# A change to a kernel

A Trainium2 kernel in Tile for eight cores. Each change is traced through the code before it is run; then its result is given, and at the end why.

## The inputs

From the reference program:

~~~python
D_MODEL = 1024
BATCH = 1
SEQ = 2048
DEPTH = 1
N_MIXERS = 2
POOL_EXPAND = 2
D_POOL = POOL_EXPAND * D_MODEL
POOL_WINDOWS = (2, 4, 8, 16)
N_POOL_GROUPS = len(POOL_WINDOWS)
POOL_GROUP = D_POOL // N_POOL_GROUPS
HEAD_DIM = 64
N_HEADS = D_MODEL // HEAD_DIM
N_KV = 4
HPG = N_HEADS // N_KV
D_ATT = N_HEADS * HEAD_DIM
D_KV = N_KV * HEAD_DIM
N_BRANCH = 3
CMP_BLOCK = 32
CMP_STRIDE = 16
CMP_HIDDEN = 4 * HEAD_DIM
SEL_BLOCK = 64
SEL_TOPN = 8
WINDOW = 256
Q_BLOCK = 64
NSA_SPLITS = (D_ATT, D_KV, D_KV, D_KV, D_KV, D_KV, D_KV, D_ATT, N_BRANCH * N_HEADS)
NSA_VALUE_SLOTS = (2, 4, 6)
D_NSA_IN = sum(NSA_SPLITS)
N_POOL_LAYERS = (DEPTH + N_MIXERS - 1) // N_MIXERS
N_NSA_LAYERS = DEPTH // N_MIXERS
DN_ALPHA = (2.0 * DEPTH) ** 0.25
DN_BETA = (8.0 * DEPTH) ** -0.25
LN_EPS = 1e-5
NEG_INF = -1e30
FORCE_SCORE = 1e9
kernel_name = 'hybrid_pool_nsa_deepnorm'
_drawn_inputs = setup_float32
def setup_float32(seed: int = 0) -> dict:
    key = jax.random.key(0)
    k = jax.random.split(key, 16)
    nA, nB = N_POOL_LAYERS, N_NSA_LAYERS
    def nrm(kk, shape, scale):
        return jax.random.normal(kk, shape, jnp.float32) * scale
    pool_col = jnp.asarray(np.concatenate([np.full(D_POOL, DN_BETA), np.ones(D_POOL)]), dtype=jnp.float32)
    nsa_col = jnp.asarray(np.concatenate([np.full(n, DN_BETA if s in NSA_VALUE_SLOTS else 1.0)
                                          for s, n in enumerate(NSA_SPLITS)]), dtype=jnp.float32)
    return {
        'x': nrm(k[0], (BATCH, SEQ, D_MODEL), 1.0),
        'ln_g': 1.0 + nrm(k[1], (DEPTH, D_MODEL), 0.02),
        'ln_b': nrm(k[2], (DEPTH, D_MODEL), 0.02),
        'pool_w_in': nrm(k[3], (nA, D_MODEL, 2 * D_POOL), D_MODEL ** -0.5) * pool_col,
        'pool_w_grp': nrm(k[4], (nA, N_POOL_GROUPS, POOL_GROUP, POOL_GROUP), POOL_GROUP ** -0.5),
        'pool_scale': 1.0 + nrm(k[5], (nA, D_POOL), 0.02),
        'pool_w_out': nrm(k[6], (nA, D_POOL, D_MODEL), D_POOL ** -0.5 * DN_BETA),
        'nsa_w_in': nrm(k[7], (nB, D_MODEL, D_NSA_IN), D_MODEL ** -0.5) * nsa_col,
        'nsa_cmp_pos_k': nrm(k[8], (nB, CMP_BLOCK, HEAD_DIM), 0.02),
        'nsa_cmp_w1_k': nrm(k[9], (nB, CMP_BLOCK * HEAD_DIM, CMP_HIDDEN), (CMP_BLOCK * HEAD_DIM) ** -0.5),
        'nsa_cmp_w2_k': nrm(k[10], (nB, CMP_HIDDEN, HEAD_DIM), CMP_HIDDEN ** -0.5),
        'nsa_cmp_pos_v': nrm(k[11], (nB, CMP_BLOCK, HEAD_DIM), 0.02),
        'nsa_cmp_w1_v': nrm(k[12], (nB, CMP_BLOCK * HEAD_DIM, CMP_HIDDEN), (CMP_BLOCK * HEAD_DIM) ** -0.5),
        'nsa_cmp_w2_v': nrm(k[13], (nB, CMP_HIDDEN, HEAD_DIM), CMP_HIDDEN ** -0.5),
        'nsa_w_out': nrm(k[14], (nB, D_ATT, D_MODEL), D_ATT ** -0.5 * DN_BETA),
    }
def setup_float32(seed=0):
    import zlib
    import numpy as np
    out = dict(_drawn_inputs(seed))
    spreads = {}
    factors = {'ln_b': 2.781, 'pool_scale': 8.0}
    for name, (base, spread) in spreads.items():
        noise = np.random.default_rng([zlib.crc32(name.encode()), seed]).standard_normal(out[name].shape)
        drawn = base * np.exp(spread * noise) if base else spread * noise
        out[name] = __import__('jax').numpy.asarray(drawn.astype(out[name].dtype))
    for name, factor in factors.items():
        out[name] = (out[name] * factor).astype(out[name].dtype)
    return out
def setup_inputs():
    return {k: jnp.asarray(v).astype(jnp.bfloat16) for k, v in setup_float32(0).items()}
~~~

## The kernel

This version passes the check below.

~~~python
import numpy as np
import concourse.bass as bass
from concourse import mybir
from concourse.libnrt import PhysicalAddress, get_dma_mask_from_physical
from concourse.masks import make_identity
from concourse.replica_groups import logical_to_physical_core_id
BF = mybir.dt.bfloat16
F32 = mybir.dt.float32
ALU = mybir.AluOpType
AF = mybir.ActivationFunctionType
ET = mybir.EngineType
S, D, DP, NG = 2048, 1024, 2048, 4
WINS = (2, 4, 8, 16)
ALPHA = 2.0 ** 0.25 * 1.0
EPS = 1e-5
GROUPS = [list(range(8))]
def input_shard_spec():
    return {"pool_w_grp": (None, ("core_a", "core_b"), None, None)}
def core_table():
    t = np.zeros((8, 72), np.float32)
    for r in range(8):
        t[r, 0] = 0.0 if r == 0 else 1.0
        t[r, 1] = 1.0 / WINS[r // 2]
        for g, w in enumerate(WINS):
            for j in range(16):
                t[r, 8 + g * 16 + j] = w / min(r * 256 + j + 1, w)
    return t
def rank0_of(arm):
    base = arm.logical - arm.logical % 8
    return base
def kernel(tc, ins, outs):
    nc = tc.nc
    x, win, wgrp = ins["x"], ins["pool_w_in"], ins["pool_w_grp"]
    wout, scale_in = ins["pool_w_out"], ins["pool_scale"]
    ln_g, ln_b = ins["ln_g"], ins["ln_b"]
    out = outs[0]
    alpha = 2.0 ** 0.25
    table = nc.inline_tensor(core_table(), name="core_table")
    with tc.sbuf_pool(name="const", bufs=1) as cp, tc.psum_pool(name="acc", bufs=4) as ps, tc.psum_pool(
        name="yps", bufs=1
    ) as yps:
        ident = cp.tile([128, 128], BF, name="ident")
        make_identity(nc, ident[:])
        epsT = cp.tile([128, 1], F32, name="epsT")
        nc.vector.memset(epsT[:], EPS)
        tab = cp.tile([128, 72], F32, name="tab")
        xn = cp.tile([128, 2, D], BF, name="xn")
        xh = cp.tile([16, D], BF, name="xh")
        xT = cp.tile([128, 8, 272], BF, name="xT")
        xp = cp.tile([128, NG, 8, 256], BF, name="xp")
        sz = cp.tile([128, 16, 256], BF, name="sz")
        gT = cp.tile([128, 16, 256], BF, name="gT")
        wo = cp.tile([128, 16, D], BF, name="wo")
        gB = cp.tile([128, D], BF, name="gB")
        bB = cp.tile([128, D], BF, name="bB")
        scn = cp.tile([16, 128], BF, name="scn")
        scT = cp.tile([128, 16], F32, name="scT")
        wcm = cp.tile([128, 4, 512], BF, name="wcm")
        wca = cp.tile([128, 8, 4 * 512], BF, name="wca")
        r32 = cp.tile([128, D], F32, name="r32")
        yb = cp.tile([128, 2, D], BF, name="yb")
        st = cp.tile([128, 2, 2, 6], F32, name="st")
        mv = cp.tile([128, 2, 2], F32, name="mv")
        rs = cp.tile([128, 2, 2], F32, name="rs")
        pid = nc.sync.partition_id()
        pida = nc.scalar.partition_id()
        with tc.sbuf_pool(name="early", bufs=1) as ep:
            wz = ep.tile([128, 4, 8, 512], BF, name="wz")
            wu = ep.tile([128, 4, 512], BF, name="wu")
            wuT = ep.tile([128, 4, 4, 128], BF, name="wuT")
            wg = ep.tile([128, 4, 512], BF, name="wg")
            sA = ep.tile([128, 8, 272], BF, name="sA")
            sB = ep.tile([128, 8, 272], BF, name="sB")
            xw = ep.tile([128, 8, 272], BF, name="xw")
            kh, grp = pid % 2, pid // 2
            nc.sync.dma_start(
                out=wu[:],
                in_=win[0, bass.ds(kh * 512, 512), bass.ds(grp * 512, 512)].rearrange("(a p) c -> p a c", p=128),
            )
            nc.scalar.dma_start(
                out=xn[:], in_=x[0, bass.ds(pida * 256, 256), :].rearrange("(a p) c -> p a c", p=128)
            )
            nc.sync.dma_start(out=wg[:], in_=wgrp[0, 0].rearrange("(a p) c -> p a c", p=128))
            nc.scalar.dma_start(out=xh[:], in_=x[0, bass.ds(((pida + 7) % 8) * 256 + 240, 16), :])
            nc.scalar.dma_start(out=tab[:], in_=table[bass.ds(pida, 1), :].broadcast_to([128, 72]))
            for b in range(4):
                nc.sync.dma_start(
                    out=wz[:, b],
                    in_=win[0, :, DP + b * 512 : DP + (b + 1) * 512].rearrange("(a p) c -> p a c", p=128),
                )
            nc.gpsimd.dma_start(out=scn[:], in_=scale_in[0].rearrange("(a p) -> a p", p=128))
            nc.gpsimd.dma_start(out=gB[:], in_=ln_g[0:1, :].broadcast_to([128, D]))
            nc.gpsimd.dma_start(out=bB[:], in_=ln_b[0:1, :].broadcast_to([128, D]))
            for a in range(4):
                pt = ps.tile([128, 4, 128], BF, name="pt", tag="acc")
                for c in range(4):
                    nc.tensor.transpose(pt[:, c], wu[:, a, c * 128 : (c + 1) * 128], ident[:])
                nc.vector.tensor_copy(wuT[:, :, a, :], pt[:])
            for tt in range(2):
                for h in range(2):
                    pt = ps.tile([128, 4, 128], BF, name="ptx", tag="acc")
                    for c in range(4):
                        k = h * 4 + c
                        nc.tensor.transpose(pt[:, c], xn[:, tt, k * 128 : (k + 1) * 128], ident[:])
                    nc.scalar.copy(xT[:, h * 4 : h * 4 + 4, 16 + tt * 128 : 16 + (tt + 1) * 128], pt[:])
            pth = ps.tile([128, 8, 16], BF, name="pth", tag="acc")
            for k in range(8):
                nc.tensor.transpose(pth[:, k], xh[:, k * 128 : (k + 1) * 128], ident[:16, :16])
            nc.vector.tensor_scalar(
                out=xT[:, :, 0:16], in0=pth[:], scalar1=tab[:, 0:1], scalar2=None, op0=ALU.mult
            )
            psc = ps.tile([128, 16], BF, name="psc", tag="acc")
            nc.tensor.transpose(psc[:], scn[:], ident[:16, :16])
            nc.vector.tensor_copy(scT[:], psc[:])
            for a in range(4):
                pw = ps.tile([128, 512], F32, name="pw", tag="acc")
                for c in range(4):
                    nc.tensor.matmul(pw[:], wuT[:, c, a, :], wg[:, c, :], start=(c == 0), stop=(c == 3))
                nc.scalar.activation(wcm[:, a, :], pw[:], AF.Copy, scale=tab[:, 1:2])
            with tc.collective(replica_groups=GROUPS, shared_outs=[wca[:]], sems=1) as cc:
                inc = cc.remote_dma_broadcast_einops(
                    wca[:], wcm[:].rearrange("p a c -> p (a c)"), remote_sem=cc.sems[0], repeat="R p f -> S p R f"
                )
                cc.wait_inc(cc.sems[0], inc, acquire=[wca[:]])
            for q in range(4):
                nc.sync.dma_start(
                    out=wo[:, q * 4 : q * 4 + 4],
                    in_=wout[0, q * 512 : (q + 1) * 512, :].rearrange("(a p) c -> p a c", p=128),
                )
            for c2 in range(8):
                pz = ps.tile([128, 2, 256], F32, name="pz", tag="acc")
                for i in range(2):
                    c = c2 * 2 + i
                    for k in range(8):
                        nc.tensor.matmul(
                            pz[:, i],
                            wz[:, c // 4, k, (c % 4) * 128 : (c % 4 + 1) * 128],
                            xT[:, k, 16:272],
                            start=(k == 0),
                            stop=(k == 7),
                        )
                nc.scalar.activation(sz[:, c2 * 2 : c2 * 2 + 2], pz[:], AF.Silu)
            prev, lo = xT, 0
            for g, w in enumerate(WINS):
                cur = sA if g % 2 == 0 else sB
                hw = w // 2
                nlo = lo + hw
                nc.vector.tensor_tensor(
                    out=cur[:, :, nlo:272], in0=prev[:, :, nlo:272], in1=prev[:, :, nlo - hw : 272 - hw], op=ALU.add
                )
                nc.vector.tensor_scalar(
                    out=xw[:, :, 16:272], in0=xT[:, :, 16:272], scalar1=float(w), scalar2=None, op0=ALU.mult
                )
                nc.vector.tensor_tensor(
                    out=xp[:, g, :, 16:256], in0=cur[:, :, 32:272], in1=xw[:, :, 32:272], op=ALU.subtract
                )
                fix = cp.tile([128, 8, 16], F32, name="fix", bufs=2)
                nc.vector.tensor_tensor(
                    out=fix[:],
                    in0=cur[:, :, 16:32],
                    in1=tab[:, 8 + g * 16 : 24 + g * 16].unsqueeze(1).broadcast_to([128, 8, 16]),
                    op=ALU.mult,
                )
                nc.vector.tensor_tensor(
                    out=xp[:, g, :, 0:16], in0=fix[:], in1=xw[:, :, 16:32], op=ALU.subtract
                )
                prev, lo = cur, nlo
        with tc.sbuf_pool(name="late", bufs=1) as lp:
            rbuf = [lp.tile([128, 8, D], BF, name=f"rbuf{t}") for t in range(2)]
            for c2 in range(8):
                pm = ps.tile([128, 2, 256], F32, name="pm", tag="acc")
                for i in range(2):
                    c = c2 * 2 + i
                    g, dc = c // 4, c % 4
                    for k in range(8):
                        off = (k % 4) * 512 + dc * 128
                        nc.tensor.matmul(
                            pm[:, i],
                            wca[:, 2 * g + k // 4, off : off + 128],
                            xp[:, g, k, :],
                            start=(k == 0),
                            stop=(k == 7),
                        )
                for i in range(2):
                    c = c2 * 2 + i
                    nc.vector.scalar_tensor_tensor(
                        out=gT[:, c],
                        in0=pm[:, i],
                        scalar=scT[:, c : c + 1],
                        in1=sz[:, c],
                        op0=ALU.mult,
                        op1=ALU.mult,
                    )
            with tc.collective(replica_groups=GROUPS, shared_outs=[rbuf[0][:], rbuf[1][:]], sems=2) as cc:
                for tt in range(2):
                    for h in range(2):
                        py = yps.tile([128, 512], F32, name=f"py{tt}{h}")
                        sl = slice(h * 512, (h + 1) * 512)
                        for c in range(16):
                            nc.tensor.matmul(
                                py[:],
                                gT[:, c, tt * 128 : (tt + 1) * 128],
                                wo[:, c, sl],
                                start=(c == 0),
                                stop=(c == 15),
                            )
                        nc.vector.scalar_tensor_tensor(
                            out=r32[:, sl], in0=xn[:, tt, sl], scalar=alpha, in1=py[:], op0=ALU.mult, op1=ALU.add
                        )
                        nc.vector.bn_stats(st[:, tt, h], r32[:, sl])
                    nc.vector.bn_aggr(mv[:, tt], st[:, tt])
                    nc.scalar.activation(rs[:, tt, 1:2], mv[:, tt, 1:2], AF.Sqrt, bias=epsT[:])
                    nc.vector.reciprocal(rs[:, tt, 0:1], rs[:, tt, 1:2])
                    for h in range(2):
                        sl = slice(h * 512, (h + 1) * 512)
                        nc.vector.tensor_scalar(
                            out=r32[:, sl],
                            in0=r32[:, sl],
                            scalar1=mv[:, tt, 0:1],
                            scalar2=rs[:, tt, 0:1],
                            op0=ALU.subtract,
                            op1=ALU.mult,
                        )
                        nc.vector.tensor_tensor(out=r32[:, sl], in0=r32[:, sl], in1=gB[:, sl], op=ALU.mult)
                        nc.vector.tensor_tensor(out=yb[:, tt, sl], in0=r32[:, sl], in1=bB[:, sl], op=ALU.add)
                    for arm in tc.SwitchCoreId([ET.Pool, ET.SP]):
                        rank = arm.logical % 8
                        dst_phys = logical_to_physical_core_id(arm.logical - rank, arm.node_id_4) % 128
                        mask = get_dma_mask_from_physical(arm.pa.phys % 128, dst_phys)
                        if rank == 0:
                            cc.wait_entry_barrier(synchronizes=[rbuf[tt][:]])
                            total = 0
                            for r in range(1, 8):
                                src = logical_to_physical_core_id(arm.logical + r, arm.node_id_4) % 128
                                total += bin(get_dma_mask_from_physical(src, dst_phys)).count("1")
                            cc.wait_inc(cc.sems[tt], total, acquire=[rbuf[tt][:]])
                            nc.sync.dma_start(out=out[0, tt * 128 : tt * 128 + 128, :], in_=yb[:, tt])
                            nc.sync.dma_start(
                                out=out[0].rearrange("(r t p) c -> p r t c", t=2, p=128)[:, 1:8, tt],
                                in_=rbuf[tt][:, 1:8],
                            )
                        else:
                            pa = PhysicalAddress.from_phys(dst_phys)
                            cc.remote_dma(
                                rbuf[tt][:, rank],
                                yb[:, tt],
                                remote_sem=cc.sems[tt],
                                pid=pa.pnc,
                                routing_id=pa.rid,
                                dma_engine_mask=mask,
                            )
~~~

## The check

Each version is built for the chip and then run in the instruction-level simulator with its race detector on. The run must end, and the outputs must be finite and agree with the reference within bounds. A version can fail by a data race, a semaphore race, a deadlock, NaN or inf, wrong values, a read of memory that it has not written, or a refusal by the build. The simulator fills memory that was never written with NaN and refuses most reads of bytes that still belong to an earlier tile. Tile gives a tile its slot at its first write; tiles of one tag take their slots in the order in which the code first writes them, while other ready work may be reordered; a deadlock over slots is found when the kernel is built.

## Change 1, to the kernel above

~~~diff
--- before.py
+++ after.py
@@ -11,8 +11,9 @@
 ET = mybir.EngineType
 S, D, DP, NG = 2048, 1024, 2048, 4
 WINS = (2, 4, 8, 16)
-ALPHA = 2.0 ** 0.25 * 1.0
+ALPHA = 2.0 ** 0.25
 EPS = 1e-5
+ORDER = (1, 2, 4, 5, 3, 6, 7)
 GROUPS = [list(range(8))]
 def input_shard_spec():
     return {"pool_w_grp": (None, ("core_a", "core_b"), None, None)}
@@ -25,121 +26,144 @@
             for j in range(16):
                 t[r, 8 + g * 16 + j] = w / min(r * 256 + j + 1, w)
     return t
-def rank0_of(arm):
-    base = arm.logical - arm.logical % 8
-    return base
 def kernel(tc, ins, outs):
     nc = tc.nc
     x, win, wgrp = ins["x"], ins["pool_w_in"], ins["pool_w_grp"]
     wout, scale_in = ins["pool_w_out"], ins["pool_scale"]
     ln_g, ln_b = ins["ln_g"], ins["ln_b"]
     out = outs[0]
-    alpha = 2.0 ** 0.25
     table = nc.inline_tensor(core_table(), name="core_table")
-    with tc.sbuf_pool(name="const", bufs=1) as cp, tc.psum_pool(name="acc", bufs=4) as ps, tc.psum_pool(
-        name="yps", bufs=1
-    ) as yps:
+    with tc.sbuf_pool(name="const", bufs=1) as cp, tc.psum_pool(name="acc", bufs=8) as ps:
+        def bank(shape, dtype, name):
+            return ps.tile(shape, dtype, name=name, tag="acc")
         ident = cp.tile([128, 128], BF, name="ident")
         make_identity(nc, ident[:])
+        warm = cp.tile([128, 512], BF, name="warm")
+        nc.vector.memset(warm[:], 0.0)
         epsT = cp.tile([128, 1], F32, name="epsT")
         nc.vector.memset(epsT[:], EPS)
+        alphaT = cp.tile([128, 1], F32, name="alphaT")
+        nc.vector.memset(alphaT[:], ALPHA)
+        junk = cp.tile([128, 1], F32, name="junk")
+        nc.scalar.activation(junk[:], epsT[:], AF.Silu)
         tab = cp.tile([128, 72], F32, name="tab")
         xn = cp.tile([128, 2, D], BF, name="xn")
         xh = cp.tile([16, D], BF, name="xh")
         xT = cp.tile([128, 8, 272], BF, name="xT")
-        xp = cp.tile([128, NG, 8, 256], BF, name="xp")
+        xp = [cp.tile([128, 8, 256], BF, name=f"xp{g}") for g in range(NG)]
         sz = cp.tile([128, 16, 256], BF, name="sz")
         gT = cp.tile([128, 16, 256], BF, name="gT")
-        wo = cp.tile([128, 16, D], BF, name="wo")
+        wo = [cp.tile([128, 4, D], BF, name=f"wo{q}") for q in range(4)]
         gB = cp.tile([128, D], BF, name="gB")
         bB = cp.tile([128, D], BF, name="bB")
         scn = cp.tile([16, 128], BF, name="scn")
         scT = cp.tile([128, 16], F32, name="scT")
-        wcm = cp.tile([128, 4, 512], BF, name="wcm")
-        wca = cp.tile([128, 8, 4 * 512], BF, name="wca")
-        r32 = cp.tile([128, D], F32, name="r32")
-        yb = cp.tile([128, 2, D], BF, name="yb")
-        st = cp.tile([128, 2, 2, 6], F32, name="st")
-        mv = cp.tile([128, 2, 2], F32, name="mv")
-        rs = cp.tile([128, 2, 2], F32, name="rs")
-        pid = nc.sync.partition_id()
-        pida = nc.scalar.partition_id()
+        wcm = cp.tile([128, 2, 4, 256], BF, name="wcm")
+        wca = [cp.tile([128, 8, 1024], BF, name=f"wca{p}") for p in range(2)]
+        yb = [cp.tile([128, D], BF, name=f"yb{t}") for t in range(2)]
         with tc.sbuf_pool(name="early", bufs=1) as ep:
-            wz = ep.tile([128, 4, 8, 512], BF, name="wz")
+            wz = [ep.tile([128, 8, 512], BF, name=f"wz{b}") for b in range(4)]
             wu = ep.tile([128, 4, 512], BF, name="wu")
             wuT = ep.tile([128, 4, 4, 128], BF, name="wuT")
             wg = ep.tile([128, 4, 512], BF, name="wg")
             sA = ep.tile([128, 8, 272], BF, name="sA")
             sB = ep.tile([128, 8, 272], BF, name="sB")
             xw = ep.tile([128, 8, 272], BF, name="xw")
-            kh, grp = pid % 2, pid // 2
-            nc.sync.dma_start(
-                out=wu[:],
-                in_=win[0, bass.ds(kh * 512, 512), bass.ds(grp * 512, 512)].rearrange("(a p) c -> p a c", p=128),
-            )
-            nc.scalar.dma_start(
-                out=xn[:], in_=x[0, bass.ds(pida * 256, 256), :].rearrange("(a p) c -> p a c", p=128)
-            )
-            nc.sync.dma_start(out=wg[:], in_=wgrp[0, 0].rearrange("(a p) c -> p a c", p=128))
+            def load_wz(b, k0, k1):
+                nc.sync.dma_start(
+                    out=wz[b][:, k0:k1],
+                    in_=win[0, k0 * 128 : k1 * 128, DP + b * 512 : DP + (b + 1) * 512].rearrange(
+                        "(a p) c -> p a c", p=128
+                    ),
+                )
+            with tc.manual_schedule(engines={ET.SP}):
+                load_wz(0, 0, 2)
+                pid = nc.sync.partition_id()
+                kh, grp = pid % 2, pid // 2
+                load_wz(0, 2, 8)
+                nc.sync.dma_start(
+                    out=wu[:],
+                    in_=win[0, bass.ds(kh * 512, 512), bass.ds(grp * 512, 512)].rearrange("(a p) c -> p a c", p=128),
+                )
+                nc.sync.dma_start(out=wg[:], in_=wgrp[0, 0].rearrange("(a p) c -> p a c", p=128))
+                for b in range(1, 4):
+                    load_wz(b, 0, 8)
+            pida = nc.scalar.partition_id()
+            for tt in range(2):
+                nc.scalar.dma_start(out=xn[:, tt], in_=x[0, bass.ds(pida * 256 + tt * 128, 128), :])
             nc.scalar.dma_start(out=xh[:], in_=x[0, bass.ds(((pida + 7) % 8) * 256 + 240, 16), :])
             nc.scalar.dma_start(out=tab[:], in_=table[bass.ds(pida, 1), :].broadcast_to([128, 72]))
-            for b in range(4):
-                nc.sync.dma_start(
-                    out=wz[:, b],
-                    in_=win[0, :, DP + b * 512 : DP + (b + 1) * 512].rearrange("(a p) c -> p a c", p=128),
-                )
+            with tc.manual_schedule(engines={ET.PE}):
+                pwm = bank([128, 512], F32, "pwm")
+                for i in range(9):
+                    nc.tensor.matmul(pwm[:], warm[:, 0:128], warm[:], start=True, stop=True)
+                for tt in range(2):
+                    for h in range(2):
+                        pt = bank([128, 4, 128], BF, "ptx")
+                        for c in range(4):
+                            k = h * 4 + c
+                            nc.tensor.transpose(pt[:, c], xn[:, tt, k * 128 : (k + 1) * 128], ident[:])
+                        dst = xT[:, h * 4 : h * 4 + 4, 16 + tt * 128 : 16 + (tt + 1) * 128]
+                        if h == 0:
+                            nc.scalar.copy(dst, pt[:])
+                        else:
+                            nc.vector.tensor_copy(dst, pt[:])
+                def zchunk(c2):
+                    pz = bank([128, 2, 256], F32, "pz")
+                    for i in range(2):
+                        c = c2 * 2 + i
+                        for k in range(8):
+                            nc.tensor.matmul(
+                                pz[:, i],
+                                wz[c // 4][:, k, (c % 4) * 128 : (c % 4 + 1) * 128],
+                                xT[:, k, 16:272],
+                                start=(k == 0),
+                                stop=(k == 7),
+                            )
+                    nc.scalar.activation(sz[:, c2 * 2 : c2 * 2 + 2], pz[:], AF.Silu)
+                zchunk(0)
+                pth = bank([128, 8, 16], BF, "pth")
+                for k in range(8):
+                    nc.tensor.transpose(pth[:, k], xh[:, k * 128 : (k + 1) * 128], ident[:16, :16])
+                nc.vector.tensor_scalar(
+                    out=xT[:, :, 0:16], in0=pth[:], scalar1=tab[:, 0:1], scalar2=None, op0=ALU.mult
+                )
+                zchunk(1)
+                for a in range(4):
+                    pt = bank([128, 4, 128], BF, "pt")
+                    for c in range(4):
+                        nc.tensor.transpose(pt[:, c], wu[:, a, c * 128 : (c + 1) * 128], ident[:])
+                    nc.vector.tensor_copy(wuT[:, :, a, :], pt[:])
+                psc = bank([128, 16], BF, "psc")
+                nc.tensor.transpose(psc[:], scn[:], ident[:16, :16])
+                nc.vector.tensor_scalar(
+                    out=scT[:], in0=psc[:], scalar1=1.0 / ALPHA, scalar2=None, op0=ALU.mult
+                )
+                for a in range(4):
+                    pw = bank([128, 2, 256], F32, "pw")
+                    for c in range(4):
+                        nc.tensor.matmul(pw[:], wuT[:, c, a, :], wg[:, c, :], start=(c == 0), stop=(c == 3))
+                    nc.scalar.activation(wcm[:, :, a, :], pw[:], AF.Copy, scale=tab[:, 1:2])
+                for c2 in range(2, 8):
+                    zchunk(c2)
+            with tc.collective(replica_groups=GROUPS, shared_outs=[wca[0][:], wca[1][:]], sems=2) as cc:
+                for p in range(2):
+                    inc = cc.remote_dma_broadcast_einops(
+                        wca[p][:],
+                        wcm[:, p].rearrange("p a c -> p (a c)"),
+                        remote_sem=cc.sems[p],
+                        repeat="R p f -> S p R f",
+                    )
+                    cc.wait_inc(cc.sems[p], inc, acquire=[wca[p][:]])
+                with tc.issue_after(cc.last_trigger.ins):
+                    for q in range(4):
+                        nc.gpsimd.dma_start(
+                            out=wo[q][:],
+                            in_=wout[0, q * 512 : (q + 1) * 512, :].rearrange("(a p) c -> p a c", p=128),
+                        )
+                    nc.gpsimd.dma_start(out=gB[:], in_=ln_g[0:1, :].broadcast_to([128, D]))
+                    nc.gpsimd.dma_start(out=bB[:], in_=ln_b[0:1, :].broadcast_to([128, D]))
             nc.gpsimd.dma_start(out=scn[:], in_=scale_in[0].rearrange("(a p) -> a p", p=128))
-            nc.gpsimd.dma_start(out=gB[:], in_=ln_g[0:1, :].broadcast_to([128, D]))
-            nc.gpsimd.dma_start(out=bB[:], in_=ln_b[0:1, :].broadcast_to([128, D]))
-            for a in range(4):
-                pt = ps.tile([128, 4, 128], BF, name="pt", tag="acc")
-                for c in range(4):
-                    nc.tensor.transpose(pt[:, c], wu[:, a, c * 128 : (c + 1) * 128], ident[:])
-                nc.vector.tensor_copy(wuT[:, :, a, :], pt[:])
-            for tt in range(2):
-                for h in range(2):
-                    pt = ps.tile([128, 4, 128], BF, name="ptx", tag="acc")
-                    for c in range(4):
-                        k = h * 4 + c
-                        nc.tensor.transpose(pt[:, c], xn[:, tt, k * 128 : (k + 1) * 128], ident[:])
-                    nc.scalar.copy(xT[:, h * 4 : h * 4 + 4, 16 + tt * 128 : 16 + (tt + 1) * 128], pt[:])
-            pth = ps.tile([128, 8, 16], BF, name="pth", tag="acc")
-            for k in range(8):
-                nc.tensor.transpose(pth[:, k], xh[:, k * 128 : (k + 1) * 128], ident[:16, :16])
-            nc.vector.tensor_scalar(
-                out=xT[:, :, 0:16], in0=pth[:], scalar1=tab[:, 0:1], scalar2=None, op0=ALU.mult
-            )
-            psc = ps.tile([128, 16], BF, name="psc", tag="acc")
-            nc.tensor.transpose(psc[:], scn[:], ident[:16, :16])
-            nc.vector.tensor_copy(scT[:], psc[:])
-            for a in range(4):
-                pw = ps.tile([128, 512], F32, name="pw", tag="acc")
-                for c in range(4):
-                    nc.tensor.matmul(pw[:], wuT[:, c, a, :], wg[:, c, :], start=(c == 0), stop=(c == 3))
-                nc.scalar.activation(wcm[:, a, :], pw[:], AF.Copy, scale=tab[:, 1:2])
-            with tc.collective(replica_groups=GROUPS, shared_outs=[wca[:]], sems=1) as cc:
-                inc = cc.remote_dma_broadcast_einops(
-                    wca[:], wcm[:].rearrange("p a c -> p (a c)"), remote_sem=cc.sems[0], repeat="R p f -> S p R f"
-                )
-                cc.wait_inc(cc.sems[0], inc, acquire=[wca[:]])
-            for q in range(4):
-                nc.sync.dma_start(
-                    out=wo[:, q * 4 : q * 4 + 4],
-                    in_=wout[0, q * 512 : (q + 1) * 512, :].rearrange("(a p) c -> p a c", p=128),
-                )
-            for c2 in range(8):
-                pz = ps.tile([128, 2, 256], F32, name="pz", tag="acc")
-                for i in range(2):
-                    c = c2 * 2 + i
-                    for k in range(8):
-                        nc.tensor.matmul(
-                            pz[:, i],
-                            wz[:, c // 4, k, (c % 4) * 128 : (c % 4 + 1) * 128],
-                            xT[:, k, 16:272],
-                            start=(k == 0),
-                            stop=(k == 7),
-                        )
-                nc.scalar.activation(sz[:, c2 * 2 : c2 * 2 + 2], pz[:], AF.Silu)
             prev, lo = xT, 0
             for g, w in enumerate(WINS):
                 cur = sA if g % 2 == 0 else sB
@@ -152,7 +176,7 @@
                     out=xw[:, :, 16:272], in0=xT[:, :, 16:272], scalar1=float(w), scalar2=None, op0=ALU.mult
                 )
                 nc.vector.tensor_tensor(
-                    out=xp[:, g, :, 16:256], in0=cur[:, :, 32:272], in1=xw[:, :, 32:272], op=ALU.subtract
+                    out=xp[g][:, :, 16:256], in0=cur[:, :, 32:272], in1=xw[:, :, 32:272], op=ALU.subtract
                 )
                 fix = cp.tile([128, 8, 16], F32, name="fix", bufs=2)
                 nc.vector.tensor_tensor(
@@ -162,90 +186,104 @@
                     op=ALU.mult,
                 )
                 nc.vector.tensor_tensor(
-                    out=xp[:, g, :, 0:16], in0=fix[:], in1=xw[:, :, 16:32], op=ALU.subtract
+                    out=xp[g][:, :, 0:16], in0=fix[:], in1=xw[:, :, 16:32], op=ALU.subtract
                 )
                 prev, lo = cur, nlo
         with tc.sbuf_pool(name="late", bufs=1) as lp:
             rbuf = [lp.tile([128, 8, D], BF, name=f"rbuf{t}") for t in range(2)]
-            for c2 in range(8):
-                pm = ps.tile([128, 2, 256], F32, name="pm", tag="acc")
-                for i in range(2):
-                    c = c2 * 2 + i
-                    g, dc = c // 4, c % 4
-                    for k in range(8):
-                        off = (k % 4) * 512 + dc * 128
-                        nc.tensor.matmul(
-                            pm[:, i],
-                            wca[:, 2 * g + k // 4, off : off + 128],
-                            xp[:, g, k, :],
-                            start=(k == 0),
-                            stop=(k == 7),
-                        )
-                for i in range(2):
-                    c = c2 * 2 + i
-                    nc.vector.scalar_tensor_tensor(
-                        out=gT[:, c],
-                        in0=pm[:, i],
-                        scalar=scT[:, c : c + 1],
-                        in1=sz[:, c],
-                        op0=ALU.mult,
-                        op1=ALU.mult,
-                    )
-            with tc.collective(replica_groups=GROUPS, shared_outs=[rbuf[0][:], rbuf[1][:]], sems=2) as cc:
+            t32 = lp.tile([128, D], BF, name="t32", bufs=2)
+            with tc.manual_schedule(engines={ET.PE}):
+                for p in range(2):
+                    for g in range(NG):
+                        pm = bank([128, 2, 256], F32, "pm")
+                        for i in range(2):
+                            for k in range(8):
+                                off = (k % 4) * 256 + i * 128
+                                nc.tensor.matmul(
+                                    pm[:, i],
+                                    wca[p][:, 2 * g + k // 4, off : off + 128],
+                                    xp[g][:, k, :],
+                                    start=(k == 0),
+                                    stop=(k == 7),
+                                )
+                        for i in range(2):
+                            c = g * 4 + p * 2 + i
+                            nc.vector.scalar_tensor_tensor(
+                                out=gT[:, c],
+                                in0=pm[:, i],
+                                scalar=scT[:, c : c + 1],
+                                in1=sz[:, c],
+                                op0=ALU.mult,
+                                op1=ALU.mult,
+                            )
+                cols = ((0, 512), (512, 256), (768, 256))
+                pys = []
                 for tt in range(2):
-                    for h in range(2):
-                        py = yps.tile([128, 512], F32, name=f"py{tt}{h}")
-                        sl = slice(h * 512, (h + 1) * 512)
+                    py = []
+                    for c0, n in cols:
+                        b = bank([128, n], F32, "py")
                         for c in range(16):
                             nc.tensor.matmul(
-                                py[:],
+                                b[:],
                                 gT[:, c, tt * 128 : (tt + 1) * 128],
-                                wo[:, c, sl],
+                                wo[c // 4][:, c % 4, c0 : c0 + n],
                                 start=(c == 0),
                                 stop=(c == 15),
                             )
-                        nc.vector.scalar_tensor_tensor(
-                            out=r32[:, sl], in0=xn[:, tt, sl], scalar=alpha, in1=py[:], op0=ALU.mult, op1=ALU.add
+                            if c == 0:
+                                for e in range(c0 // 128, (c0 + n) // 128):
+                                    nc.tensor.matmul(
+                                        b[:, e * 128 - c0 : e * 128 - c0 + 128],
+                                        xT[:, e, 16 + tt * 128 : 16 + (tt + 1) * 128],
+                                        ident[:],
+                                        start=False,
+                                        stop=False,
+                                    )
+                        py.append(b)
+                    pys.append(py)
+            with tc.collective(replica_groups=GROUPS, shared_outs=[rbuf[0][:], rbuf[1][:]], sems=14) as cc:
+                for tt in range(2):
+                    st = lp.tile([128, 3, 6], F32, name="st", bufs=2)
+                    mv = lp.tile([128, 2], F32, name="mv", bufs=2)
+                    sd = lp.tile([128, 3], F32, name="sd", bufs=2)
+                    for j in range(3):
+                        nc.vector.bn_stats(st[:, j], pys[tt][j][:])
+                    nc.vector.bn_aggr(mv[:], st[:])
+                    nc.scalar.activation(sd[:, 0:1], mv[:, 1:2], AF.Sqrt, bias=epsT[:], scale=ALPHA * ALPHA)
+                    nc.vector.tensor_tensor(out=sd[:, 1:2], in0=alphaT[:], in1=sd[:, 0:1], op=ALU.divide)
+                    nc.vector.scalar_tensor_tensor(
+                        out=sd[:, 2:3], in0=mv[:, 0:1], scalar=-1.0, in1=sd[:, 1:2], op0=ALU.mult, op1=ALU.mult
+                    )
+                    tn = lp.tile([128, D], BF, name="tn", bufs=2)
+                    for j, (c0, n) in enumerate(cols):
+                        sl = slice(c0, c0 + n)
+                        nc.scalar.activation(
+                            tn[:, sl], pys[tt][j][:], AF.Identity, bias=sd[:, 2:3], scale=sd[:, 1:2]
                         )
-                        nc.vector.bn_stats(st[:, tt, h], r32[:, sl])
-                    nc.vector.bn_aggr(mv[:, tt], st[:, tt])
-                    nc.scalar.activation(rs[:, tt, 1:2], mv[:, tt, 1:2], AF.Sqrt, bias=epsT[:])
-                    nc.vector.reciprocal(rs[:, tt, 0:1], rs[:, tt, 1:2])
-                    for h in range(2):
-                        sl = slice(h * 512, (h + 1) * 512)
-                        nc.vector.tensor_scalar(
-                            out=r32[:, sl],
-                            in0=r32[:, sl],
-                            scalar1=mv[:, tt, 0:1],
-                            scalar2=rs[:, tt, 0:1],
-                            op0=ALU.subtract,
-                            op1=ALU.mult,
-                        )
-                        nc.vector.tensor_tensor(out=r32[:, sl], in0=r32[:, sl], in1=gB[:, sl], op=ALU.mult)
-                        nc.vector.tensor_tensor(out=yb[:, tt, sl], in0=r32[:, sl], in1=bB[:, sl], op=ALU.add)
+                    for sl in (slice(0, 512), slice(512, 1024)):
+                        nc.vector.tensor_tensor(out=tn[:, sl], in0=tn[:, sl], in1=gB[:, sl], op=ALU.mult)
+                        nc.vector.tensor_tensor(out=yb[tt][:, sl], in0=tn[:, sl], in1=bB[:, sl], op=ALU.add)
                     for arm in tc.SwitchCoreId([ET.Pool, ET.SP]):
                         rank = arm.logical % 8
-                        dst_phys = logical_to_physical_core_id(arm.logical - rank, arm.node_id_4) % 128
-                        mask = get_dma_mask_from_physical(arm.pa.phys % 128, dst_phys)
+                        phys = lambda r: logical_to_physical_core_id(arm.logical - rank + r, arm.node_id_4) % 128
+                        mask = lambda r: get_dma_mask_from_physical(phys(r), phys(0))
                         if rank == 0:
                             cc.wait_entry_barrier(synchronizes=[rbuf[tt][:]])
-                            total = 0
-                            for r in range(1, 8):
-                                src = logical_to_physical_core_id(arm.logical + r, arm.node_id_4) % 128
-                                total += bin(get_dma_mask_from_physical(src, dst_phys)).count("1")
-                            cc.wait_inc(cc.sems[tt], total, acquire=[rbuf[tt][:]])
-                            nc.sync.dma_start(out=out[0, tt * 128 : tt * 128 + 128, :], in_=yb[:, tt])
-                            nc.sync.dma_start(
-                                out=out[0].rearrange("(r t p) c -> p r t c", t=2, p=128)[:, 1:8, tt],
-                                in_=rbuf[tt][:, 1:8],
-                            )
+                            nc.sync.dma_start(out=out[0, tt * 128 : tt * 128 + 128, :], in_=yb[tt][:])
+                            for r in ORDER:
+                                cc.wait_inc(
+                                    cc.sems[tt * 7 + r - 1], bin(mask(r)).count("1"), acquire=[rbuf[tt][:, r]]
+                                )
+                                nc.sync.dma_start(
+                                    out=out[0, r * 256 + tt * 128 : r * 256 + tt * 128 + 128, :], in_=rbuf[tt][:, r]
+                                )
                         else:
-                            pa = PhysicalAddress.from_phys(dst_phys)
+                            pa = PhysicalAddress.from_phys(phys(0))
                             cc.remote_dma(
                                 rbuf[tt][:, rank],
-                                yb[:, tt],
-                                remote_sem=cc.sems[tt],
+                                yb[tt][:],
+                                remote_sem=cc.sems[tt * 7 + rank - 1],
                                 pid=pa.pnc,
                                 routing_id=pa.rid,
-                                dma_engine_mask=mask,
-                            )
+                                dma_engine_mask=mask(rank),
+                            )
~~~

### Trace

1. The hunks, in the diff's order.
   - Constants: `ALPHA` becomes the same number without `* 1.0`, `ORDER` is added, and `rank0_of` and `alpha` go.
   - Pools: `ps` has eight slots and `yps` goes. Every PSUM tile comes from `bank`, tag `acc`.
   - Const tiles: `warm`, `alphaT`, `junk` are new. `xp`, `wo`, `wca`, `yb` become lists. `wcm` is `[128, 2, 4, 256]`.
   - Loads: `wz` is a list loaded through `load_wz`. `xn` is loaded in two halves.
   - PE block: warm-up, transposes, `zchunk`, `pth`, `psc`, `pw`, under `manual_schedule`.
   - First collective: two sends, two semaphores. `wo`, `gB`, `bB` load on gpsimd under `issue_after`.
   - The `scn` load is a context line. Added lines stand above it and removed lines below it.
   - Pool loop: `xp[g]` indices only.
   - Late block: `pm` by half `p`, `py` with residual matmuls, a new layer norm, fourteen semaphores for the gather.

2. PSUM slots. Could eight `acc` slots be too many, or wedge? The Trainium skill's PSUM page gives eight 2 KiB banks per partition. `[128, 512]` F32 is 2048 bytes, one bank, and 8 × 2 KiB = 16 KiB fits. Tile allocations in order: `pwm` 1, `ptx` 2 to 5, `pz` 6, `pth` 7, `pz` 8, then the first `pt` needs slot 1 again. `pwm` has no reader and is released after its ninth matmul, so the slot is free. At the end, eight `pm` tiles are each drained by two `scalar_tensor_tensor`, and the six `py` tiles need six slots. The consumers of `pm` do not depend on `py`, so no cycle forms here.

3. Accumulation in `py`. Does the identity matmul break the group? For columns 512 to 768, `c == 0` has `start=True` over `b[:]`, 256 columns, and sets the bits there. Then `e` runs 4, 5 with slices 0:128 and 128:256, `start=False`, and adds. Each `c` from 1 to 15 adds as well. Every identity write lies in columns already set, and the tile has a bank to itself. Operand check: `xT[:, e, 16+tt*128 ...]` is `[128 features, 128 tokens]`; its transpose times `ident` gives tokens by features `e*128` onward. The sum is x + y.

4. Scaling. Is the residual weight right? `scT` is scale/ALPHA, so the bank holds x + y/ALPHA, which is the old value r over ALPHA. The variance v gives `sd0 = sqrt(ALPHA² v + EPS)`, then `sd1 = ALPHA/sd0` and `sd2 = -mean*sd1`. That equals (r − mean r)/sqrt(var r + EPS). The algebra agrees.

5. `bn_stats` chunks have 512, 256 and 256 columns, unlike the old equal halves. Whether `bn_aggr` weighs them depends on counts in the six fields; no printed line contradicts that, and the Trainium skill does not say.

6. The split weights. `pw` as `[128, 2, 256]` takes 512 columns from `wg[:, c, :]`, and `wcm[:, :, a, :]` receives half p, column i. In slot R of `wca[p]`, the offset is `a*256 + col`. `pm` reads `off = (k % 4)*256 + i*128`; k=0, i=0 gives 0, k=5, i=1 gives 384, k=7, i=1 gives 896, ending at 1024. Output chunk `c = g*4 + p*2 + i` runs from 0 to 15 over all loops. The indices close.

7. Write before read, tile by tile, in code order. `warm` by memset before `pwm`; `xn` by the two scalar DMAs before `ptx`; `wz[b]` by `load_wz` before `zchunk`; `xh` and `tab` before `pth`; `wu` and `wg` before `pt` and `pw`; `alphaT` and `epsT` by memset. `wo`, `gB`, `bB` are written before the late block. One tile remains: `scn`.

8. Who writes `scn` before `psc`? The reader, inside the PE block, is `nc.tensor.transpose(psc[:], scn[:], ident[:16, :16])`. The only writer is `nc.gpsimd.dma_start(out=scn[:], in_=scale_in[0].rearrange("(a p) -> a p", p=128))`. In the earlier version that line came before all transposes. In the diff it is unmarked, and the whole PE block and the first collective are added above it. In the new file the order is therefore: PE block with `psc`, collective with `wo`, `gB`, `bB`, then the `scn` load.

9. Could Tile still order the load first? Dependencies are tracked from the traced access history, so a DMA traced after the transpose is a write after a read: it waits for the transpose rather than the reverse. `manual_schedule(engines={ET.PE})` fixes PE order and supplies no data. No other line names `scn`, and the pool's `scn` tile is `bufs=1` with no earlier tile under that name. The transpose reads 16 × 128 bf16 elements that nothing has written, on every schedule. It also reads before the tile's first write, which is when Tile gives the slot. Finding: `psc` consumes unwritten memory.

10. Consequence in values, if the read were let through: NaN from unwritten `scn` would go to `psc`, `scT`, then through `scalar=scT[:, c : c + 1]` into all of `gT` and the outputs. The read itself comes first.

11. Gather semaphores. Rank r uses index `tt*7 + r - 1`: r=1, tt=0 gives 0; r=5, tt=0 gives 4; r=7, tt=1 gives 13, within fourteen. Each has one sender and one wait of `bin(mask(r)).count("1")`, and `ORDER` lists 1 to 7 once each. Rows `r*256 + tt*128` match the slot. The `phys` and `mask` lambdas are used within their own arm. This closes.

12. Operands and space. `nc.vector.tensor_tensor` with `ALU.divide` has SBUF inputs only. `activation` reads PSUM with `[128,1]` bias and scale. `scT` reads one PSUM input. gpsimd issues DMAs, none touching PSUM. `warm` adds 1 KiB, `t32` and `tn` add 4 KiB each in the late pool, and the removed `r32` frees 4 KiB, so the growth is small.

13. Weighing. Every other place closes or lacks only an unprinted rule. Step 8 is certain on every schedule: the transpose is traced before the sole write of `scn`. It is met as a read of memory never written, ahead of any NaN in an output. The forecast is a failure of that kind, whether the build or the simulator reports it.

Verdict before the run: it reads memory that it has not written, or goes out of bounds (chance of passing: 3 in 100).

### Result

The version produced NaN or inf.

~~~text
concourse.bass_interp.WorkerFailure: Worker process crashed during simulation: 1 (exit code 1), 2 (exit code 1), 3 (exit code 1), 4 (exit code 1), 5 (exit code 1), 6 (exit code 1), 7 (exit code 1), 8 (exit code 1)
Worker 1 raised bass_rust.NonfiniteError: psc_273 has 2048 nan elements, 100%
(The other workers' errors are in this exception's `raised`, and on stderr.)
~~~

## Trying a fix

Steps 8 and 9 found this fault. The message's `psc_273` is the `psc` tile of `bank([128, 16], BF, "psc")`, whose 128 × 16 = 2048 elements are all NaN in worker 1. The load of `scn` must be traced before the PE block.

~~~diff
--- before.py
+++ after.py
@@ -89,4 +89,5 @@
                 for b in range(1, 4):
                     load_wz(b, 0, 8)
+            nc.gpsimd.dma_start(out=scn[:], in_=scale_in[0].rearrange("(a p) -> a p", p=128))
             pida = nc.scalar.partition_id()
             for tt in range(2):
@@ -164,5 +165,4 @@
                     nc.gpsimd.dma_start(out=gB[:], in_=ln_g[0:1, :].broadcast_to([128, D]))
                     nc.gpsimd.dma_start(out=bB[:], in_=ln_b[0:1, :].broadcast_to([128, D]))
-            nc.gpsimd.dma_start(out=scn[:], in_=scale_in[0].rearrange("(a p) -> a p", p=128))
             prev, lo = xT, 0
             for g, w in enumerate(WINS):
~~~

The load of `scn` is now traced before the transpose into `psc`, so the transpose waits for it and all 2048 elements are finite. The load needs no PE result, so it adds no cycle, and no tile or semaphore is added. The remaining risk lies in code the NaN hid: `bn_aggr` over chunks of 512, 256 and 256 columns, bf16 rounding of `tn`, and the gather over 14 semaphores. Steps 3, 4, 6 and 11 support a pass. Chance of passing: 87 in 100.

The patched version stopped with an error in the simulator.

~~~text
concourse.bass_interp.WorkerFailure: Worker process crashed during simulation: 1 (exit code 1), 2 (exit code 1), 3 (exit code 1), 4 (exit code 1), 5 (exit code 1), 6 (exit code 1), 7 (exit code 1), 8 (exit code 1)
Worker 1 raised NotImplementedError: DVE TensorTensor wait:S[Activation_88]>=16 out=[dt.float32@sd_731_set+1:[[3, 128], [1, 1]]] in=[dt.float32@alphaT_109_set:[[1, 128], [1, 1]], dt.float32@sd_731_set:[[3, 128], [1, 1]]] op=AluOpType.divide  update:S[DVE_88]++1 layer=timed_kernel: divide has no VectorE implementation on trn2 (neuron-cc rejects it); use GpSimd
(The other workers' errors are in this exception's `raised`, and on stderr.)
~~~

### A second try, on top of the first

The first fault is gone: the run passes `psc` and reaches the layer norm, where another fault that the NaN hid now shows. Worker 1 stops at a DVE TensorTensor that reads `alphaT_109_set` and `sd_731_set` and writes `sd_731_set+1`, with `AluOpType.divide`. That is the added line with `out=sd[:, 1:2]` and `op=ALU.divide`, and the message says VectorE has no divide on trn2. Step 12 checked only where its operands lie. The repair can supply `ALPHA/sd0` by operations that VectorE has. `nc.vector.reciprocal`, as the kernel before the change used, followed by a multiplication by `alphaT` gives it. This keeps the chain on VectorE. No other printed line divides on an engine.

~~~diff
--- before.py
+++ after.py
@@ -251,5 +251,6 @@
                     nc.vector.bn_aggr(mv[:], st[:])
                     nc.scalar.activation(sd[:, 0:1], mv[:, 1:2], AF.Sqrt, bias=epsT[:], scale=ALPHA * ALPHA)
-                    nc.vector.tensor_tensor(out=sd[:, 1:2], in0=alphaT[:], in1=sd[:, 0:1], op=ALU.divide)
+                    nc.vector.reciprocal(sd[:, 1:2], sd[:, 0:1])
+                    nc.vector.tensor_tensor(out=sd[:, 1:2], in0=alphaT[:], in1=sd[:, 1:2], op=ALU.mult)
                     nc.vector.scalar_tensor_tensor(
                         out=sd[:, 2:3], in0=mv[:, 0:1], scalar=-1.0, in1=sd[:, 1:2], op0=ALU.mult, op1=ALU.mult
~~~

Column 1 of `sd` becomes `1/sd0` and then `ALPHA/sd0`, the value that `sd[:, 2:3]` and the `Identity` activations expect. Both operations stand in the passing kernel, and the in-place multiplication covers one column with equal input and output ranges. No tile or semaphore is added. Still unrun are the activations with two pointer operands, the bf16 products in `tn` and the gather over 14 semaphores, and the weighting of unequal `bn_stats` chunks is unconfirmed, so some risk remains. Chance of passing: 87 in 100.

The patched version passed the check.

The run confirms both mends together: `psc` no longer stops it, and `ALPHA/sd0` comes from operations VectorE has. The patch cures both faults and adds one more VectorE instruction per `tt`; it was not run on a chip. The first cause's "must be traced before the PE block" asks too much: before the transpose into `psc` is enough. The move of the `scn` load was run alone in the first try and stopped at the divide; the second mend was not run without the first. `t32` is still allocated and never written, and could go.

## Why change 1 failed

Tile builds dependencies in the order in which accesses are traced, and never-written memory is NaN by the check's own statement. Before the change the load of `scn` was traced above its transpose, so the transpose waited for it.

The second rule is the simulator's message: VectorE on trn2 has no divide, wherever the operands lie. The kernel before the change was protected because it used `nc.vector.reciprocal` and then multiplied.

A chip would be harmed by the first fault too, by the code's own order: the transpose takes whatever bytes the tile's place holds, and `pool_scale` reaches `scn` only after `psc` has used it, so nothing in this run puts the scales into `scT`. Not run.

The trace in hindsight. Steps 8 and 9 decided the first fault rightly. The form of the report was missed: step 10 says "The read itself comes first", and step 13 says "met as a read of memory never written". In fact the read was let through, and a `NonfiniteError` on `psc` came first. The build also went through, so step 13's "whether the build or the simulator reports it" is settled for the simulator.

The trace missed the second fault. Step 4 checked the algebra of `ALPHA/sd0` and step 12 the memory of the operands of `ALU.divide`, but neither asked whether VectorE has the operation. Step 13's "Every other place closes or lacks only an unprinted rule" therefore passed over it; that rule became known only from the second message.

Step 5 rested on unprinted behaviour of `bn_aggr`; the patched version keeps the 512, 256 and 256 chunks and agrees with the reference within the check's bounds. It also keeps the identity matmuls of step 3, the eight slots of step 2 and the fourteen semaphores of step 11.

To carry over. When a block that reads a tile is moved up or inserted in a Tile kernel, find each read tile's write in the new file's trace order, including unchanged context lines that the insertion has pushed below the reader. A load traced after its only reader waits for that reader. For each operation that a change introduces, ask also whether its engine has it, and not only whether its operands and algebra are right.
